# A change to a kernel

A Trainium2 kernel in raw Bass. Each change is traced through the code before it is run; then its result is given, and at the end why.

## The inputs

From the reference program:

~~~python
D_MODEL = 1024
BATCH = 1
SEQ = 256
DEPTH = 2
CTX_LEN = 256
GRID_W = 64
N_MIXERS = 4
ALPHA = (2 * DEPTH) ** 0.25
BETA = (8 * DEPTH) ** -0.25
LN_EPS = 1e-5
ATT_HEADS = 8
ATT_HEAD_DIM = D_MODEL // (2 * ATT_HEADS)
ROPE_THETA = 10000.0
Q_BLOCK = 128
POOL_WINDOWS = (2, 4, 8, 16)
POOL_GROUP = D_MODEL // len(POOL_WINDOWS)
FFT_GROUPS = 4
FFT_GROUP = D_MODEL // FFT_GROUPS
HY_BANDS = 16
HY_EMB = 2 * HY_BANDS + 1
HY_FILTER_HIDDEN = 64
HY_TARGET = 1e-2
HY_FAST = 0.3
HY_SLOW = 1.5
N_EXPERTS = 16
N_GROUPS = 4
EXPERTS_PER_GROUP = N_EXPERTS // N_GROUPS
TOP_K = 2
D_EXPERT = 1024
MOE_BLOCK = 256
kernel_name = "hybrid_diffusion_interleaved_moe_trunk"
_drawn_inputs = setup_inputs
def setup_inputs(seed: int = 0) -> dict:
    key = jax.random.key(seed)
    ks = list(jax.random.split(key, 40))
    f32 = jnp.float32
    def nrm(i, shape, s):
        return jax.random.normal(ks[i], shape, f32) * s
    nA, nB, nC, nD = n_layers_of(0), n_layers_of(1), n_layers_of(2), n_layers_of(3)
    D = D_MODEL
    return {
        "x": nrm(0, (BATCH, SEQ, D), 1.0),
        "c": nrm(1, (BATCH, D), 1.0),
        "ctx": nrm(2, (BATCH, CTX_LEN, D), 1.0),
        "c_ctx": nrm(3, (D,), 1.0),
        "mod_w": nrm(4, (DEPTH, D, 6 * D), 0.3 * D ** -0.5),
        "mod_b": nrm(5, (DEPTH, 6 * D), 0.02),
        "ln_g": 1.0 + nrm(6, (DEPTH, 2, D), 0.02),
        "ln_b": nrm(7, (DEPTH, 2, D), 0.02),
        "attn_wqkv": nrm(8, (nA, D, 3 * D), D ** -0.5),
        "attn_wo": nrm(9, (nA, D, D), BETA * D ** -0.5),
        "attn_lam": nrm(10, (nA, 4, ATT_HEAD_DIM), 0.1),
        "attn_subln": 1.0 + nrm(11, (nA, 2 * ATT_HEAD_DIM), 0.02),
        "pool_w": nrm(12, (nB, len(POOL_WINDOWS), POOL_GROUP, POOL_GROUP), BETA * POOL_GROUP ** -0.5),
        "pool_scale": 1.0 + nrm(13, (nB, D), 0.02),
        "fnet_w": nrm(14, (nC, D, D), BETA * D ** -0.5),
        "fnet_b": nrm(15, (nC, D), 0.02),
        "hy_win": nrm(16, (nD, D, 3 * D), D ** -0.5),
        "hy_bin": nrm(17, (nD, 3 * D), 0.02),
        "hy_conv_w": nrm(18, (nD, 3, 3 * D), 3 ** -0.5),
        "hy_conv_b": nrm(19, (nD, 3 * D), 0.02),
        "hy_f1": nrm(20, (nD, HY_EMB, HY_FILTER_HIDDEN), HY_EMB ** -0.5),
        "hy_fb1": nrm(21, (nD, HY_FILTER_HIDDEN), 0.02),
        "hy_f2": nrm(22, (nD, HY_FILTER_HIDDEN, HY_FILTER_HIDDEN), HY_FILTER_HIDDEN ** -0.5),
        "hy_fb2": nrm(23, (nD, HY_FILTER_HIDDEN), 0.02),
        "hy_f3": nrm(24, (nD, HY_FILTER_HIDDEN, 2 * D), 0.02),
        "hy_freq": 1.0 + nrm(25, (nD, HY_FILTER_HIDDEN), 0.02),
        "hy_skip": nrm(26, (nD, D), 0.1),
        "hy_wo": nrm(27, (nD, D, D), BETA * D ** -0.5),
        "hy_bo": nrm(28, (nD, D), 0.02),
        "router_w": nrm(29, (D, N_EXPERTS), D ** -0.5),
        "router_b": nrm(30, (N_EXPERTS,), 0.01),
        "moe_wg": nrm(31, (DEPTH, N_EXPERTS, D, D_EXPERT), D ** -0.5),
        "moe_wu": nrm(32, (DEPTH, N_EXPERTS, D, D_EXPERT), D ** -0.5),
        "moe_wd": nrm(33, (DEPTH, N_EXPERTS, D_EXPERT, D), BETA * D_EXPERT ** -0.5),
    }
def setup_inputs(seed=0):
    import zlib
    import numpy as np
    out = dict(_drawn_inputs(seed))
    spreads = {}
    factors = {}
    for name, (base, spread) in spreads.items():
        noise = np.random.default_rng([zlib.crc32(name.encode()), seed]).standard_normal(out[name].shape)
        drawn = base * np.exp(spread * noise) if base else spread * noise
        out[name] = __import__('jax').numpy.asarray(drawn.astype(out[name].dtype))
    for name, factor in factors.items():
        out[name] = (out[name] * factor).astype(out[name].dtype)
    return out
~~~

## The kernel

This version passes the check below. Parts that the changes do not touch are left out, as marked.

~~~python
import math
from contextlib import ExitStack
import concourse.bass as bass
from concourse import mybir
F32 = mybir.dt.float32
I32 = mybir.dt.int32
ALU = mybir.AluOpType
ACT = mybir.ActivationFunctionType
AX = mybir.AxisListType.X
P = 128
D = 1024
KT = D // P
TOK = 256
TT = TOK // P
NB = 512
HALF = D // 2
HEADS, HD = 8, 64
HPJ = 4
KEYS = 2 * TOK
KEYT = KEYS // P
NE, NG, EG = 16, 4, 4
SLOTS = 64
# ... lines 23 to 26 left out
SCALE = HD ** -0.5
NMOD = 6 * D // NB
# ... lines 29 to 31 left out
UNIT = 4096
# ... lines 33 to 41 left out
SUMS = [(0, m) for m in range(4, NMOD)] + [(1, m) for m in range(NMOD)]
SUMS0 = NMOD - 4
NSUM = len(SUMS)
EARLY_BC = [(0, m) for m in range(4, 10)]
# ... lines 46 to 48 left out
BC = [(0, m) for m in range(4)] + EARLY_BC + TAIL_BC[0, 12] + TAIL_BC[0, 13] + TAIL_BC[1, 12]
# ... lines 50 to 58 left out
GROUPS = [(kind, j, t) for j in range(2) for kind, n in (("q", 2), ("k", 4), ("v", 4)) for t in range(n)]
EVAC, _n = [], {"dve": 0, "act": 0}
for _kind, _j, _t in GROUPS:
    _e = "dve" if _kind == "q" or (_kind == "k" and _t < TT) else "act"
    EVAC.append((_e, _n[_e]))
    _n[_e] += 1
QK = [g for g, (kind, _, _) in enumerate(GROUPS) if kind != "v"]
# ... lines 66 to 77 stand in the diff
C_LT = C_PLUS + 1
C_END = C_LT + EG * EG
def constants():
    import numpy as np
    c = np.zeros((P, C_END), np.float32)
    i = np.arange(P)
# ... lines 84 to 93 left out
    half = HD // 2
# ... lines 95 to 99 left out
    q = HD // 4
    sign = np.repeat(np.array([-1, 1, -1, 1], np.float32), q)
    rope = np.stack([np.cos(ang), np.sin(ang) * sign], 1).astype(np.float32)
    rope = np.ascontiguousarray(rope.reshape(TT, P, 2 * HD).transpose(1, 0, 2).reshape(P, -1))
# ... lines 104 to 110 left out
def trunk(nc, x, c, ctx, c_ctx, mod_w, mod_b, ln_g, ln_b, attn_wqkv, attn_wo, attn_lam, attn_subln,
          pool_w, pool_scale, router_w, router_b, moe_wg, moe_wu, moe_wd, consts, rope, band, out):
    with ExitStack() as st:
        def sb(name, n, dt=F32, p=P):
            return st.enter_context(nc.sbuf_tensor(name, [p, n], dt))
        sems = {}
        def sem(name):
            if name not in sems:
                sems[name] = st.enter_context(nc.semaphore(name))
# ... lines 120 to 126 stand in the diff
        work = sb("work", 2 * D)
        cst = sb("cst", C_END)
        rows = [sb(f"rows{i}", NB, p=NMOD) for i in range(DEPTH)]
        modp = sb("modp", 2 * NB)
        pick = sb("pick", 2 * P, p=NMOD)
        rw = sb("rw", KT * NE)
        rb = sb("rb", NE)
        cs = sb("cs", KT * 32)
        stat = sb("stat", 16)
        mv = sb("mv", 4)
        small = sb("small", 6 * 2 * NE)
        pair = sb("pair", 2 * TT * NG * EG * EG)
        nchunk = sb("nchunk", 1, I32)
        ps = st.enter_context(nc.psum_tensor("ps", [P, 8, NB], F32))
        ident = cst[:, C_ID:C_ID + P]
        row_b, row_g = modp[0:NMOD, 0:NB], modp[0:NMOD, NB:2 * NB]
        def slot(s):
            return ring[:, s * UNIT:(s + 1) * UNIT]
        hT = ring[:, 4 * UNIT:5 * UNIT].rearrange("p (k t) -> p k t", k=KT)
# ... lines 146 to 152 stand in the diff
        nat = [h2[:, 0:NB], h2[:, NB:2 * NB]]
        rtmp = [h2[:, 2 * NB:3 * NB], h2[:, 3 * NB:4 * NB]]
        pr = [work[:, b * 2 * NB:(b + 1) * 2 * NB].rearrange("p (n k) -> p n k", n=2) for b in range(2)]
        att = [tra[:, b * NB:(b + 1) * NB] for b in range(2)]
        aT = [tra[:, (2 + b) * NB:(3 + b) * NB] for b in range(2)]
        oT = tra[:, :].rearrange("p (k t) -> p k t", k=KT)
        ropes = mod[:, 5 * D:5 * D + 256].rearrange("p (t c n) -> p t c n", t=TT, c=2)
        lamb = mod[:, 5 * D + 256:5 * D + 512]
        ltmp = mod[:, 5 * D + 512:5 * D + 640]
        mx = small[:, 0:4].rearrange("p (b n) -> p b n", b=2)
        nb = small[:, 4:8].rearrange("p (b n) -> p b n", b=2)
        sm = small[:, 8:12].rearrange("p (b n) -> p b n", b=2)
        rs = small[:, 12:16].rearrange("p (b n) -> p b n", b=2)
        rl = small[:, 16:18]
        ss = small[:, 32:48].rearrange("p (t h) -> p t h", t=TT)
        lam = small[:, 48:56]
        ors = small[:, 64:80].rearrange("p (t h) -> p t h", t=TT)
        subln = mod[:, 5 * D + 640:5 * D + 768]
# ... lines 171 to 193 left out
            return (v + SHIFT) % RING, v // RING + 1
        def landed(eng, v, turns=0):
            s, n = ring_slot(v)
            eng.wait_ge(sem(f"ring_loaded_{s}"), turns * (16 * GU // RING) + 16 * n)
        def used(eng, v, turns=0):
# ... lines 199 to 204 stand in the diff
                early_used(eng, (kind, j))
            else:
                eng.wait_ge(sem("qkv_done"), sum(1 for k2, _, t2 in GROUPS[:g + 1] if t2 != (1 if k2 == "q" else 3)))
        def mixed(eng, layer, t, h):
            if layer == 0:
# ... lines 210 to 213 left out
            elif (t, h) == (1, 1):
# ... lines 215 to 217 left out
        def tail(layer):
            v = LAYER_BASE[layer] + (TURNS - 1) * GU
            for kind, n in (TAIL0 if layer == 0 else [("e", 12 + j) for j in range(GRP)]):
                yield kind, n, v
                v += EU if kind == "e" else 1
        def walk(eng, layer, expert, broadcasts=None, pool_unit=None, others=None):
# ... lines 224 to 227 left out
            for kind, n, v in tail(layer):
                if kind == "e":
# ... lines 230 to 234 left out
                elif pool_unit is not None:
# ... lines 236 to 255 left out
        def _(sp):
            def load(dst, src, s):
                sp.dma_start(dst, src).then_inc(s, 16)
            for u, (kind, i) in enumerate(PHASE_A):
# ... lines 260 to 264 left out
                load(slot(s).rearrange("p (k n) -> p k n", k=KT), columns(w, n), sem(f"early_loaded_{s}"))
            def slot_free(v, turns=0):
                if isinstance(turns, int) and v < 2:
                    sp.wait_ge(sem("summed"), NSUM - 1 + v)
# ... lines 269 to 274 left out
            def load_expert(layer, e, v, turns=0):
                for n in range(EU):
# ... lines 277 to 279 left out
                    src = w[bass.ds(e, 1), (n % 2) * HALF:(n % 2 + 1) * HALF, :].rearrange("e (k p) n -> p (e k) n", p=P)
                    load(slot(s).rearrange("p (k n) -> p k n", k=4), src, sem(f"ring_loaded_{s}"))
            for layer in range(DEPTH):
# ... lines 283 to 289 left out
                def further_loads(last):
                    def body(n, e):
                        used(sp, last)
                        sp.wait_ge(sem(f"x{layer}_down"), n + 1)
                        for u in range(EU):
                            w = (moe_wg, moe_wu, moe_wd)[u // 2][layer]
                            src = w[bass.ds(e, 1), (u % 2) * HALF:(u % 2 + 1) * HALF, :]\
                                .rearrange("e (k p) n -> p (e k) n", p=P)
                            load(slot(u).rearrange("p (k n) -> p k n", k=4), src, sem(f"x{layer}_loaded"))
# ... lines 299 to 312 left out
            for t in range(TT):
                sp.wait_ge(sem("xl_done"), 3 * TT + t + 1)
                load(out[0, t * P:(t + 1) * P, :], xl[:, t * D:(t + 1) * D], sem("stored"))
# ... lines 316 to 327 left out
        def _(pe):
            mm = nc.tensor.matmul
            def bank(b, p0=0, p1=P, n0=0, n1=NB):
                return ps[p0:p1, b, n0:n1]
            def turn_blocks(b, src, n=4):
                for k in range(n):
                    last = nc.tensor.transpose(bank(b, 0, P, k * P, k * P + P), src[:, k * P:k * P + P], ident)
# ... lines 335 to 339 left out
            def broadcast(b, bk):
                pe.wait_ge(sem("pick_ready"), b + 1)
                layer = BC[b][0]
                mm(bank(bk), pick[0:NMOD, (b % 2) * P:(b % 2 + 1) * P], rows[layer][0:NMOD, :],
                   start=True, stop=True).then_inc(sem("bc_done"), 1)
# ... lines 345 to 350 left out
            for m in range(4):
                w = early(("mod", m))
                for r in range(2):
                    for g in range(4):
                        k = 4 * r + g
                        last = mm(bank(3 * (m % 2), 32 * g, 32 * g + 32), cs[:, 32 * k:32 * k + 32], w[:, k, :],
                                  start=(r == 0), stop=(r == 1), skip_group_check=True)
                last.then_inc(sem("unit_used"), 1)
# ... lines 359 to 363 left out
                for bk, c0 in ((1, C_SELL), (2, C_SELC)):
                    mm(bank(bk), cst[:, c0:c0 + P], modp[:, 0:NB], start=True, stop=False)
                    mm(bank(bk), pick[0:NMOD, (m % 2) * P:(m % 2 + 1) * P], rows[0][0:NMOD, :], start=False, stop=True)\
                        .then_inc(sem("bc_done" if bk == 1 else "modc_done"), 1)
            def row_sum(n):
                layer, m = SUMS[n]
                pe.wait_ge(sem("summed"), n + 1)
                if n == SUMS0:
                    pe.wait_ge(sem("rows_ready"), 1)
                mm(bank(7, 0, NMOD), cst[:, C_ROW + NMOD - 1 - m:C_ROW + 2 * NMOD - 1 - m],
                   modp[:, (n % 2) * NB:(n % 2 + 1) * NB], start=n in (0, SUMS0), stop=n in (SUMS0 - 1, NSUM - 1),
# ... lines 375 to 385 left out
            def out_of_psum(g):
                e, n = EVAC[g]
                pe.wait_ge(sem(f"qkv_out_{e}"), n + 1)
            def group(g):
                kind, j, t = GROUPS[g]
                w = early((kind, j))
                if g >= 2:
                    out_of_psum(g - 2)
                for k in range(KT):
                    last = mm(bank(g % 2), hT[:, k, t * P:t * P + P], w[:, k, :], start=(k == 0), stop=(k == KT - 1))
                last.then_inc(sem("unit_used" if t == (1 if kind == "q" else 3) else "qkv_done"), 1)
            def turn(g):
                if g in QK_N:
                    n = QK_N[g]
                    out_of_psum(g)
                    if n:
                        pe.wait_ge(sem("qkT_copied"), n)
                    turn_blocks(6, nat[n % 2]).then_inc(sem("qkT_done"), 1)
            for g in range(10):
                group(g)
                if g:
                    turn(g - 1)
                if g >= 2:
                    row_sum(g - 2)
# ... lines 410 to 420 stand in the diff
                if s:
                    pe.wait_ge(sem("aT_copied"), s)
                turn_blocks(4, att[s % 2]).then_inc(sem("aT_done"), 1)
            def values(s):
                j, t, h = STEPS[s]
                hh = HPJ * j + h
                pe.wait_ge(sem("aT_copied"), s + 1)
                out_of_psum(9 if j == 0 else 19)
                if s:
                    pe.wait_ge(sem("o_copied"), s)
                for k in range(KEYT):
                    last = mm(bank(5, 0, P, 0, P), aT[s % 2][:, k * P:k * P + P], vv[:, k, hh * P:hh * P + P],
# ... lines 433 to 440 stand in the diff
                        prev = i
                    elif kind == "r":
# ... lines 443 to 463 stand in the diff
                for b in range(2):
                    turn_blocks((6, 4)[t] + b, osb[:, t, b * NB:(b + 1) * NB]).then_inc(sem("oT_done"), 1)
                pe.wait_ge(sem("oT_copied"), 2 * (t + 1))
                for h in range(2):
                    for k in range(KT):
                        last = mm(bank(2 * t + h), oT[:, k, t * P:t * P + P], wo[h][:, k, :],
                                  start=(k == 0), stop=(k == KT - 1))
                    last.then_inc(sem("unit_used" if t else "mix_done"), 1)
            ROUTE = (4, 6, 5, 7)
            def route(layer):
                for part in range(2 * TT):
                    t, b = part // 2, part % 2
                    pe.wait_ge(sem("tokens_ready"), 2 * TT * layer + t + 1)
                    turn_blocks(ROUTE[part], h2[:, t * D + b * NB:t * D + (b + 1) * NB]).then_inc(sem("h2T_done"), 1)
                pe.wait_ge(sem("h2T_copied"), 4 * (layer + 1))
                for t in range(TT):
                    for k in range(KT):
                        last = mm(bank(4, 0, P, NE * t, NE * t + NE), h2T[:, k, t * P:t * P + P],
                                  rw[:, k * NE:(k + 1) * NE], start=(k == 0), stop=(k == KT - 1), skip_group_check=True)
                last.then_inc(sem("logits_done"), 1)
                pe.wait_ge(sem("sel_ready"), layer + 1)
                tri, one = cst[:, C_TRI:C_TRI + P], cst[:, C_ONE:C_ONE + P]
                for lhs, t, c, first, end in ((tri, 0, 0, 1, 1), (one, 0, 1, 1, 0), (tri, 1, 1, 0, 1),
                                              (one, 0, 2, 1, 0), (one, 1, 2, 0, 1)):
                    last = mm(bank(6, 0, P, NE * c, NE * c + NE), lhs, sel[:, t, :], start=bool(first), stop=bool(end),
                              skip_group_check=True)
                last.then_inc(sem("rank_done"), 1)
            def gather():
                for k in range(KT):
                    for t in range(TT):
                        last = mm(bank(6, 0, P, SLOTS * k, SLOTS * k + SLOTS),
                                  h2[:, t * D + k * P:t * D + k * P + P], sgat[:, t, :],
                                  start=(t == 0), stop=(t == TT - 1), skip_group_check=True)
                return last
            def two_halves(b, lhs, w, k0):
                for k in range(4):
                    for h in range(2):
                        last = mm(ps[SLOTS * h:SLOTS * h + SLOTS, b, :], lhs(k0 + k), w[:, k, h * NB:(h + 1) * NB],
                                  start=(k0 + k == 0), stop=(k0 + k == KT - 1), skip_group_check=True)
                return last
            def scatter(sw):
                for t in range(TT):
                    for h in range(2):
                        last = mm(bank(2 * t + h), sw[SLOTS * h:SLOTS * h + SLOTS, t * P:t * P + P],
                                  ysb[SLOTS * h:SLOTS * h + SLOTS, :], start=False, stop=True, skip_group_check=True)
                return last
# ... lines 510 to 514 left out
            for layer in range(DEPTH):
# ... lines 516 to 548 left out
                def broadcasts(what):
                    if (1, 0) in what:
# ... lines 551 to 553 left out
                        pe.wait_ge(sem("rows_ready"), DEPTH + 1)
# ... lines 555 to 559 left out
                def pool_unit(v):
# ... lines 561 to 566 left out
                    for g in range(4):
                        for k in range(2):
                            kk = 2 * g + k
                            for t in range(TT):
                                last = mm(bank(ROUTE[g], 0, P, k * TOK, (k + 1) * TOK),
                                          h2[:, t * D + kk * P:t * D + kk * P + P], bd[:, t, g, :],
                                          start=(t == 0), stop=(t == TT - 1), skip_group_check=True)
                        last.then_inc(sem("poolT_done"), 1)
                    for t in range(TT):
                        for h in range(2):
                            pe.wait_ge(sem("poolT_copied"), 2 * h + 2 if t == 0 else 4)
                            for g in (2 * h, 2 * h + 1):
                                for k in range(2):
                                    last = mm(bank(2 * t + h, 0, P, (g % 2) * TOK, (g % 2 + 1) * TOK),
                                              poolT[:, 2 * g + k, t * P:t * P + P], pw[:, 2 * g + k, :],
                                              start=(k == 0), stop=(k == 1), skip_group_check=True)
                            last.then_inc(sem("unit_used" if (t, h) == (1, 1) else "mix_done"), 1)
                def further_experts():
                    def body(n, e):
# ... lines 586 to 590 left out
                        for b in range(2):
                            for u in range(2):
                                last = two_halves(4 + b, lambda k: xT[0][:, k, :],
                                                  slot(2 * b + u).rearrange("p (k n) -> p k n", k=4), 4 * u)
                        last.then_inc(sem(f"x{layer}_up"), 1)
# ... lines 596 to 598 left out
                        for u in range(2):
                            last = two_halves(6, down_lhs, slot(4 + u).rearrange("p (k n) -> p k n", k=4), 4 * u)
                        last.then_inc(sem(f"x{layer}_down"), 1)
# ... lines 602 to 609 left out
        @block.scalar
        def _(act):
            def bank(b, n0=0, n1=NB):
                return ps[:, b, n0:n1]
            def load(dst, src, s):
                act.dma_start(dst, src).then_inc(sem(s), 16)
# ... lines 616 to 623 stand in the diff
            load_rows(0)
            load(xl[:, :].rearrange("p (t n) -> p t n", t=TT), x[0].rearrange("(t p) n -> p t n", p=P), "x_loaded")
            load(cin, ctx[0].rearrange("(t p) n -> p t n", p=P), "ctx_loaded")
            load(mod[:, 5 * D:5 * D + 256], rope, "attn_small_loaded")
            load(lamb, attn_lam[0].rearrange("a b -> (a b)").partition_broadcast(P), "attn_small_loaded")
            load(subln, attn_subln[0].partition_broadcast(P), "attn_small_loaded")
# ... lines 630 to 636 stand in the diff
            nc.scalar.activation(lam[:, 2:4], lam[:, 0:2], ACT.Exp).then_inc(sem("lam_exp"), 1)
            for part in range(2 * KEYT):
                i, b = part // 2, part % 2
                act.wait_ge(sem("hT_done"), part + 1)
                nc.scalar.copy(hT[:, 4 * b:4 * b + 4, i * P:i * P + P],
                               bank(4 + part % 4).rearrange("p (k t) -> p k t", k=4)).then_inc(sem("hT_copied"), 1)
            def evacuate(g):
                kind, j, t = GROUPS[g]
# ... lines 645 to 647 left out
                if kind == "v":
                    dst = vv[:, t, j * NB:(j + 1) * NB]
                else:
                    n = QK_N[g]
                    act.wait_ge(sem("qkT_done"), n - 1)
                    dst = nat[n % 2]
                nc.scalar.copy(dst, bank(g % 2)).then_inc(sem("qkv_out_act"), 1)
            def copy_turned(g):
# ... lines 656 to 670 stand in the diff
                        prev = i
# ... lines 672 to 686 stand in the diff
            act.wait_ge(sem("ss_ready"), 1)
            nc.scalar.activation(small[:, 64:80], small[:, 32:48], ACT.Sqrt).then_inc(sem("ostd_ready"), 1)
            for part in range(2 * TT):
                t, b = part // 2, part % 2
                act.wait_ge(sem("oT_done"), part + 1)
                nc.scalar.copy(oT[:, 4 * b:4 * b + 4, t * P:t * P + P],
# ... lines 693 to 697 left out
            def load_norms():
                act.wait_ge(sem("rows_cleared"), 1)
                two = lambda a: a.rearrange("(m n) -> m n", n=NB)
                for row, n in ((2 * SC1, 1), (2 * SC2, 2)):
                    load(row_g[row:row + 2, :], two(ln_g[n // 2, n % 2]), "joins_loaded")
                    load(row_b[row:row + 2, :], two(ln_b[n // 2, n % 2]), "joins_loaded")
                load(row_g[2 * G1:2 * G1 + 2, :], two(pool_scale[0]), "joins_loaded")
                act.wait_ge(sem("xl_done"), TT)
                load_ln(1)
            std(0)
            for layer in range(DEPTH):
                q0 = NE * layer
                for part in range(2 * TT):
                    t, b = part // 2, part % 2
                    act.wait_ge(sem("h2T_done"), 4 * layer + part + 1)
                    nc.scalar.copy(h2T[:, 4 * b:4 * b + 4, t * P:t * P + P],
# ... lines 714 to 716 left out
                for t in range(TT):
                    nc.scalar.activation(prob[:, t, :], prob[:, t, :], ACT.Exp, bias=col[:, t:t + 1],
                                         accum_out=col[:, 2 + t:3 + t]).then_inc(sem("rexp_done"), 1)
                act.wait_ge(sem("gather_done"), q0 + 1)
                nc.scalar.copy(work[:, 0:NB], bank(6)).then_inc(sem("xT_copied"), 1)
                if layer == 0:
                    load_norms()
                def expert(e, j, v, turns, last_one):
# ... lines 725 to 727 left out
                    if not last_one:
                        act.wait_ge(sem("gather_done"), q + 2)
                        b = (j + 1) % 2
                        nc.scalar.copy(work[:, b * NB:(b + 1) * NB], bank(6)).then_inc(sem("xT_copied"), 1)
                    used(act, v + 5, turns)
                    nc.scalar.copy(ysb, bank(6)).then_inc(sem("ys_copied"), 1)
                def pool_unit(v):
                    std(1)
                    for g in range(4):
                        act.wait_ge(sem("poolT_done"), g + 1)
                        nc.scalar.copy(work[:, g * NB:(g + 1) * NB], bank((4, 6, 5, 7)[g]))\
                            .then_inc(sem("poolT_copied"), 1)
                    act.wait_ge(sem("xl_done"), 2 * TT)
                    load_ln(2)
# ... lines 742 to 747 left out
                def broadcasts(what):
                    if layer == 1:
                        act.wait_ge(sem("xl_done"), 3 * TT)
                        load_ln(3)
# ... lines 752 to 754 left out
        def _(dve):
            v_ = nc.vector
            chain = [0]
            def link(ins):
                chain[0] += 1
                ins.then_inc(sem("dve_chain"), 1)
# ... lines 761 to 766 stand in the diff
            lv = lamb.rearrange("p (a b n) -> p a b n", a=2, b=2)
            link(v_.tensor_tensor(ltmp.rearrange("p (a n) -> p a n", a=2), lv[:, :, 0, :], lv[:, :, 1, :], ALU.mult))
            v_.tensor_reduce(lam[:, 0:2], ltmp.rearrange("p (a n) -> p a n", a=2), AX, ALU.add)\
                .then_inc(sem("lam_sums"), 1)
            link(v_.tensor_scalar(subln, subln, 1.0 - LAM_INIT, None, ALU.mult))
            dve.wait_ge(sem("lam_exp"), 1)
            link(v_.tensor_tensor(lam[:, 4:5], lam[:, 3:4], lam[:, 2:3], ALU.subtract))
            link(v_.tensor_scalar(lam[:, 5:6], lam[:, 4:5], -LAM_INIT, None, ALU.add))
# ... lines 775 to 785 left out
            def broadcast_out(b, bk):
                layer, m = BC[b]
                dve.wait_ge(sem("bc_done"), b + 1)
                one = 0.0 if layer == 1 or m // 2 in (SH1, SH2) else 1.0
                v_.tensor_scalar(mod[:, m * NB:(m + 1) * NB], bank(bk), one, None, ALU.add).then_inc(sem("mod_ready"), 1)
            dve.wait_ge(sem("consts_loaded"), 16)
            for m in range(4):
# ... lines 793 to 797 left out
                broadcast_out(m, 1)
                dve.wait_ge(sem("modc_done"), m + 1)
                v_.tensor_scalar(modc[:, m * NB:(m + 1) * NB], bank(2), 0.0 if m // 2 == SH1 else 1.0, None, ALU.add)\
                    .then_inc(sem("modc_ready"), 1)
            def unit_sum(n):
                dve.wait_ge(sem(f"sum_loaded_{n % 2}"), 16 * (n // 2 + 1))
                if n >= 2:
                    dve.wait_ge(sem("row_done"), n - 1)
                w = slot(2 + n % 2).rearrange("p (k n) -> p k n", k=KT)
                acc = modp[:, (n % 2) * NB:(n % 2 + 1) * NB]
                for k in range(KT):
                    ck = cs[:, 32 * k:32 * k + 1]
                    if k == 0:
                        ins = v_.tensor_scalar(acc, w[:, 0, :], ck, None, ALU.mult)
                    else:
                        ins = v_.scalar_tensor_tensor(out=acc, in0=w[:, k, :], scalar=ck, in1=acc, op0=ALU.mult,
                                                      op1=ALU.add)
                    if k < KT - 1:
                        link(ins)
                ins.then_inc(sem("summed"), 1)
            def rows_sum(layer):
                dve.wait_ge(sem("row_done"), (SUMS0, NSUM)[layer])
                dve.wait_ge(sem(f"rows_loaded_{layer}"), 16)
                r_ = rows[layer][0:NMOD, :]
                v_.tensor_tensor(r_, r_, ps[0:NMOD, 7, :], ALU.add).then_inc(sem("rows_ready"), 1)
# ... lines 823 to 826 left out
            for i in range(KEYT):
                src = xl[:, i * D:(i + 1) * D] if i < TT else cin[:, i - TT, :]
                mm_ = mod if i < TT else modc
                link(v_.tensor_tensor(hnat[:, i, :], src, mm_[:, D:2 * D], ALU.mult))
                v_.tensor_tensor(hnat[:, i, :], hnat[:, i, :], mm_[:, 0:D], ALU.add).then_inc(sem("hnat_ready"), 1)
            dve.wait_ge(sem("hnat_ready"), KEYT)
            def evacuate(g):
                if EVAC[g][0] != "dve":
                    return
                kind, j, t = GROUPS[g]
# ... lines 837 to 842 left out
                heads = 2 * HPJ
                src = bank(g % 2)
                c_ = ropes[:, t, 0, :].unsqueeze(1).to_broadcast([P, heads, HD])
                v_.tensor_tensor(rtmp[0].rearrange("p (h n) -> p h n", h=heads), src.rearrange("p (h n) -> p h n", h=heads),
                                 c_, ALU.mult)
                q4 = HD // 4
                view = src.rearrange("p (h a b n) -> p h a b n", h=heads, a=2, b=2)
                dst = rtmp[1].rearrange("p (h a b n) -> p h a b n", h=heads, a=2, b=2)
                sn = ropes[:, t, 1, :].rearrange("p (a b n) -> p a b n", a=2, b=2)
                for a in range(2):
                    for b in range(2):
                        last = v_.tensor_tensor(dst[:, :, a, b, :], view[:, :, a, 1 - b, :],
                                                sn[:, a, b, :].unsqueeze(1).to_broadcast([P, heads, q4]), ALU.mult)
                link(last)
                v_.tensor_tensor(nat[n % 2], rtmp[0], rtmp[1], ALU.add).then_inc(sem("qkv_out_dve"), 1)
            for g in range(10):
# ... lines 859 to 889 stand in the diff
            dve.wait_ge(sem("ostd_ready"), 1)
            link(v_.reciprocal(small[:, 64:80], small[:, 64:80]))
            for t in range(TT):
                o3 = osb[:, t, :].rearrange("p (h n) -> p h n", h=HEADS)
                link(v_.tensor_tensor(o3, o3, ors[:, t, :].unsqueeze(2).to_broadcast([P, HEADS, P]), ALU.mult))
                v_.tensor_tensor(o3, o3, subln.unsqueeze(1).to_broadcast([P, HEADS, P]), ALU.mult)\
                    .then_inc(sem("o_normed"), 1)
            def fuse(shift, scale):
# ... lines 898 to 906 stand in the diff
                link(v_.tensor_scalar(r_, r_, cst[0:NMOD, C_PLUS:C_PLUS + 1], None, ALU.add))
                v_.tensor_tensor(row_b, row_b, r_, ALU.mult).then_inc(sem("terms_ready"), 1)
                dve.wait_ge(sem("terms_ready"), 1)
                link(v_.tensor_tensor(r_, r_, row_g, ALU.mult))
                dve.wait_ge(sem("terms_moved"), 1)
                v_.tensor_tensor(r_, r_, ps[0:NMOD, 7, :], ALU.add).then_inc(sem("rows_ready"), 1)
            def deepnorm(n, ready, gate, shift=None, scale=None):
                def tokens(t):
                    z = xl[:, t * D:(t + 1) * D]
                    for h in range(2):
                        c0, c1 = h * NB, (h + 1) * NB
                        ready(t, h)
                        y = h2[:, t * D + c0:t * D + c1]
                        link(v_.tensor_tensor(y, bank(2 * t + h), mod[:, gate * D + c0:gate * D + c1], ALU.mult))
                        link(v_.scalar_tensor_tensor(out=z[:, c0:c1], in0=z[:, c0:c1], scalar=ALPHA, in1=y,
                                                     op0=ALU.mult, op1=ALU.add))
                        link(v_.bn_stats(stat[:, 6 * h:6 * h + 6], z[:, c0:c1]))
                    link(v_.bn_aggr(mv[:, 0:2], stat[:, 0:12]))
                    v_.tensor_scalar(mv[:, 2:3], mv[:, 1:2], EPS, None, ALU.add).then_inc(sem("var_ready"), 1)
                    dve.wait_ge(sem("std_ready"), TT * n + t + 1)
                    link(v_.reciprocal(mv[:, 2:3], mv[:, 3:4]))
                    link(v_.tensor_scalar(z, z, mv[:, 0:1], mv[:, 2:3], ALU.subtract, ALU.mult))
                    if scale is not None:
                        hh = h2[:, t * D:(t + 1) * D]
                        link(v_.tensor_tensor(hh, z, mod[:, scale * D:(scale + 1) * D], ALU.mult))
                        v_.tensor_tensor(hh, hh, mod[:, shift * D:(shift + 1) * D], ALU.add)\
                            .then_inc(sem("tokens_ready"), 1)
                for t in range(TT):
                    tokens(t)
                    if scale is None:
                        stream(n, t)
# ... lines 938 to 945 stand in the diff
                                            ALU.is_equal)
                if s_gat is not None:
                    last.then_inc(s_gat, 1)
                if n_gat is not None:
                    n_gat()
                for t in range(TT):
                    last = v_.tensor_scalar(ssc[:, t, :], io[:, 0:P], small[:, bass.ds(e + (128 + NE * t), 1)],
                                            small[:, bass.ds(e + (64 + NE * t), 1)], ALU.is_equal, ALU.mult)
                last.then_inc(s_sc, 1)
            iota = cst[:, C_IOTA:C_IOTA + P]
            def route(layer):
# ... lines 957 to 959 left out
                link(v_.tensor_tensor(prob, bank(4, 0, TT * NE).rearrange("p (t e) -> p t e", t=TT),
                                      rb[:, :].unsqueeze(1).to_broadcast([P, TT, NE]), ALU.add))
                link(v_.tensor_reduce(col[:, 0:2], prob, AX, ALU.max))
                v_.tensor_scalar(col[:, 0:2], col[:, 0:2], -1.0, None, ALU.mult).then_inc(sem("rmax_ready"), 1)
                dve.wait_ge(sem("rexp_done"), TT * (layer + 1))
                link(v_.reciprocal(col[:, 2:4], col[:, 2:4]))
                link(v_.tensor_tensor(prob, prob, col[:, 2:4].unsqueeze(2).to_broadcast([P, TT, NE]), ALU.mult))
# ... lines 967 to 973 left out
                link(v_.tensor_tensor(pb, pb, lt.unsqueeze(1).to_broadcast(g8), ALU.mult))
                link(v_.tensor_tensor(pa, pa, pb, ALU.add))
                link(v_.tensor_reduce(rt, pa, AX, ALU.add))
                link(v_.tensor_scalar(sel, rt, float(2), None, ALU.is_lt))
                link(v_.tensor_tensor(wgt, sel, prob, ALU.mult))
                link(v_.tensor_reduce(gs, small[:, 64:96].rearrange("p (g j) -> p g j", j=EG), AX, ALU.add))
                link(v_.tensor_reduce(col[:, 4:6], gs, AX, ALU.max))
# ... lines 981 to 983 left out
                link(v_.tensor_tensor(pc, gs.unsqueeze(2).to_broadcast(g2_), lt.unsqueeze(1).to_broadcast(g2_), ALU.mult))
                link(v_.tensor_reduce(gt2, pc, AX, ALU.add))
                link(v_.scalar_tensor_tensor(out=gs, in0=gt2, scalar=0.0, in1=gs, op0=ALU.is_equal, op1=ALU.mult))
                ge = small[:, 160:168].unsqueeze(2).to_broadcast([P, TT * NG, EG])
                sg, wg_ = (small[:, a:a + 32].rearrange("p (g j) -> p g j", j=EG) for a in (32, 64))
                v_.tensor_tensor(sg, sg, ge, ALU.mult).then_inc(sem("sel_ready"), 1)
                link(v_.tensor_tensor(wg_, wg_, ge, ALU.mult))
                link(v_.tensor_reduce(col[:, 6:8], wgt, AX, ALU.add))
                link(v_.reciprocal(col[:, 6:8], col[:, 6:8]))
# ... lines 993 to 999 left out
                for n in range(1, TOK // SLOTS):
                    last = v_.tensor_scalar(col[:, 3 + n:4 + n], col[:, 8:9], float(n * SLOTS), None, ALU.is_gt)
# ... lines 1002 to 1008 left out
            for layer in range(DEPTH):
# ... lines 1010 to 1017 left out
                def expert(e, j, v, turns, last_one):
# ... lines 1019 to 1024 left out
                    v_.tensor_tensor(hmid, bank(4), sig, ALU.mult).then_inc(sem("silu_ready"), 1)
                    dve.wait_ge(sem("silu_ready"), q + 1)
                    used(dve, v + 3, turns)
                    v_.tensor_tensor(hmid, hmid, bank(5), ALU.mult).then_inc(sem("h_ready"), 1)
# ... lines 1029 to 1047 left out
                def further_experts():
# ... lines 1049 to 1053 left out
                    def body(n, e):
# ... lines 1055 to 1062 left out
                        v_.tensor_tensor(hmid, bank(4), sig, ALU.mult).then_inc(sem(x_ + "silu"), 1)
                        dve.wait_ge(sem(x_ + "silu"), n + 1)
                        v_.tensor_tensor(hmid, hmid, bank(5), ALU.mult).then_inc(sem(x_ + "h"), 1)
# ... lines 1066 to 1080 left out
def kernel(**inputs):
# ... lines 1082 to 1088 left out
    for name, a in given.items():
        arrays[f"in_{name}"] = a
        args.append(nc.dram_tensor(f"in_{name}", a.shape, mybir.dt.from_np(a.dtype), kind="ExternalInput").ap())
    args.append(nc.dram_tensor("out_latent", (1, TOK, D), F32, kind="ExternalOutput").ap())
# ... lines 1093 to 1095 left out
~~~

## The check

Each version is built for the chip and then run in the instruction-level simulator with its race detector on. The run must end, and the outputs must be finite and agree with the reference within bounds. A version can fail by a data race, a semaphore race, a deadlock, NaN or inf, wrong values, a read of memory that it has not written, or a refusal by the build. The simulator fills memory that was never written with NaN and refuses most reads of bytes that still belong to an earlier tile.

## Change 1, to the kernel above

~~~diff
--- before.py
+++ after.py
@@ -66,12 +66,13 @@
 QK_N = {g: n for n, g in enumerate(QK)}
 STEPS = [(j, t, h) for j in range(2) for t in range(TT) for h in range(HPJ)]
 NS = len(STEPS)
-FILL = {0: [("g", 10), ("g", 11)], 8: [("g", 19)]}
-FILL.update({s: [("g", 11 + s)] for s in range(1, 8)})
+FILL = {s: [] for s in range(NS + 3)}
+for _s in range(10):
+    FILL[_s].append(("g", 10 + _s))
 for _s in range(12):
-    FILL.setdefault(_s, []).append(("r", 8 + _s))
+    FILL[_s].append(("r", 8 + _s))
 for _s in range(6):
-    FILL.setdefault(9 + _s, []).append(("b", 4 + _s))
+    FILL[12 + _s // 2].append(("b", 4 + _s))
 C_ID, C_TRI, C_ONE, C_IOTA, C_SELL, C_SELC = (P * i for i in range(6))
 C_ROW = 6 * P
 C_PLUS = C_ROW + 2 * NMOD - 1
@@ -120,7 +121,8 @@
             return sems[name]
         ring = sb("ring", RING * UNIT)
         mod = sb("mod", 6 * D)
-        lng, lnb = sb("lng", D), sb("lnb", D)
+        ln = sb("ln", 2 * D)
+        lng, lnb = ln[:, 0:D], ln[:, D:2 * D]
         xl = sb("xl", TT * D)
         h2 = sb("h2", TT * D)
         tra = sb("tra", 2 * D)
@@ -146,7 +148,7 @@
         kT = ring[:, 5 * UNIT:6 * UNIT].rearrange("p (h t) -> p h t", h=HEADS)
         vv = ring[:, 6 * UNIT:7 * UNIT].rearrange("p (t n) -> p t n", t=KEYT)
         hnat = ring[:, 6 * UNIT:7 * UNIT].rearrange("p (t n) -> p t n", t=KEYT)
-        qT = ring[:, 7 * UNIT:7 * UNIT + 2048].rearrange("p (h t) -> p h t", h=HEADS)
+        qT = [a.rearrange("p (n h t) -> p n h t", n=2, h=HPJ) for a in (ring[:, 7 * UNIT:7 * UNIT + 2048], ln[:, :])]
         osb = ring[:, 7 * UNIT + 2048:8 * UNIT].rearrange("p (t n) -> p t n", t=TT)
         cin = ring[:, 7 * UNIT + 2048:8 * UNIT].rearrange("p (t n) -> p t n", t=TT)
         modc = h2[:, 0:2 * D]
@@ -199,6 +201,8 @@
             eng.wait_ge(sem("unit_used"), turns * GU + (NA + v + 1))
         def early_used(eng, unit):
             eng.wait_ge(sem("unit_used"), A_POS[unit] + 1)
+        def score_bank(s):
+            return 0 if s >= 10 and s % 2 == 0 else 2
         def group_done(eng, g):
             kind, j, t = GROUPS[g]
             if t == (1 if kind == "q" else 3):
@@ -410,11 +414,15 @@
             def scores(s):
                 j, t, h = STEPS[s]
                 pe.wait_ge(sem("qkT_copied"), 6 * (j + 1))
-                if s:
-                    pe.wait_ge(sem("exp_done"), 2 * s)
+                pe.wait_ge(sem("q_cleared"), 2)
+                if s == 10:
+                    out_of_psum(18)
+                    out_of_psum(19)
+                elif s:
+                    pe.wait_ge(sem("exp_done"), 2 * (s if s < 10 else s - 1))
                 for n in range(2):
-                    last = mm(bank(2 + n), qT[HD * n:HD * n + HD, HPJ * j + h, t * P:t * P + P],
-                              kT[HD * n:HD * n + HD, HPJ * j + h, :], start=True, stop=True)
+                    last = mm(bank(score_bank(s) + n), qT[j][:, n, h, t * P:t * P + P],
+                              kT[:, HPJ * j + h, :], start=True, stop=True)
                 last.then_inc(sem("scores_done"), 1)
             def turn_probs(s):
                 pe.wait_ge(sem("att_ready"), s + 1)
@@ -433,8 +441,8 @@
                               start=(k == 0), stop=(k == KEYT - 1))
                 last.then_inc(sem("pv_done"), 1)
             prev = 9
-            for s in range(NS + 2):
-                for kind, i in FILL.get(s, []):
+            for s in range(NS + 3):
+                for kind, i in FILL[s]:
                     if kind == "g":
                         group(i)
                         turn(prev)
@@ -443,21 +451,20 @@
                         row_sum(i)
                     else:
                         if i == 4:
-                            out_of_psum(18)
-                            out_of_psum(19)
-                            pe.wait_ge(sem("rows_ready"), 1)
+                            pe.wait_ge(sem("qkT_copied"), len(QK))
+                        elif i == 5:
+                            pe.wait_ge(sem("rows_ready"), 2)
                         else:
                             pe.wait_ge(sem("mod_ready"), i - 1)
-                        broadcast(i, i % 2)
+                        broadcast(i, 6 + i % 2)
                 if s < NS:
                     scores(s)
-                if 1 <= s <= NS:
-                    turn_probs(s - 1)
-                if s >= 2:
-                    values(s - 2)
+                if 2 <= s < NS + 2:
+                    turn_probs(s - 2)
+                if s >= 3:
+                    values(s - 3)
             wo = [early(("wo", i)) for i in range(2)]
             pe.wait_ge(sem("mod_ready"), 4 + len(EARLY_BC))
-            pe.wait_ge(sem("rows_ready"), 2)
             pe.wait_ge(sem("o_copied"), NS)
             for t in range(TT):
                 pe.wait_ge(sem("o_normed"), t + 1)
@@ -616,8 +623,8 @@
             def load_rows(layer):
                 load(rows[layer][0:NMOD, :], mod_b[layer].rearrange("(m n) -> m n", n=NB), f"rows_loaded_{layer}")
             def load_ln(n):
-                load(lng[:, :], ln_g[n // 2, n % 2].partition_broadcast(P), "ln_loaded")
-                load(lnb[:, :], ln_b[n // 2, n % 2].partition_broadcast(P), "ln_loaded")
+                load(lng, ln_g[n // 2, n % 2].partition_broadcast(P), "ln_loaded")
+                load(lnb, ln_b[n // 2, n % 2].partition_broadcast(P), "ln_loaded")
             load(crow[0:KT], c.rearrange("a (k p) -> (a k) p", p=P), "c_loaded")
             load(crow[KT:2 * KT], c_ctx.rearrange("(k p) -> k p", p=P), "c_loaded")
             load(cst[:, :], consts, "consts_loaded")
@@ -630,7 +637,6 @@
             load(rw[:, :].rearrange("p (k n) -> p k n", k=KT), router_w.rearrange("(k p) n -> p k n", p=P), "router_loaded")
             load(rb[:, :], router_b.partition_broadcast(P), "router_loaded")
             load_rows(1)
-            load_ln(0)
             act.wait_ge(sem("c_loaded"), 32)
             nc.scalar.activation(csig, crow, ACT.Sigmoid).then_inc(sem("csig_ready"), 1)
             act.wait_ge(sem("lam_sums"), 1)
@@ -656,15 +662,21 @@
                 if g in QK_N:
                     kind, j, t = GROUPS[g]
                     act.wait_ge(sem("qkT_done"), QK_N[g] + 1)
-                    dst = (qT if kind == "q" else kT)[:, HPJ * j:HPJ * (j + 1), t * P:t * P + P]
-                    nc.scalar.copy(dst, bank(6).rearrange("p (h t) -> p h t", h=HPJ)).then_inc(sem("qkT_copied"), 1)
+                    src = bank(6).rearrange("p (h t) -> p h t", h=HPJ)
+                    if kind == "k":
+                        last = nc.scalar.copy(kT[:, HPJ * j:HPJ * (j + 1), t * P:t * P + P], src)
+                    else:
+                        for n in range(2):
+                            last = nc.scalar.copy(qT[j][HD * n:HD * n + HD, n, :, t * P:t * P + P],
+                                                  src[HD * n:HD * n + HD])
+                    last.then_inc(sem("qkT_copied"), 1)
             for g in range(10):
                 evacuate(g)
                 if g:
                     copy_turned(g - 1)
             prev = 9
-            for s in range(NS + 2):
-                for kind, i in FILL.get(s, []):
+            for s in range(NS + 3):
+                for kind, i in FILL[s]:
                     if kind == "g":
                         evacuate(i)
                         copy_turned(prev)
@@ -672,15 +684,18 @@
                 if s < NS:
                     act.wait_ge(sem("nb_ready"), s + 1)
                     for n in range(2):
-                        nc.scalar.activation(pr[s % 2][:, n, :], bank(2 + n), ACT.Exp, bias=nb[:, s % 2, n:n + 1],
-                                             scale=SCALE, accum_out=sm[:, s % 2, n:n + 1]).then_inc(sem("exp_done"), 1)
-                if 1 <= s <= NS:
-                    act.wait_ge(sem("aT_done"), s)
-                    nc.scalar.copy(aT[(s - 1) % 2], bank(4)).then_inc(sem("aT_copied"), 1)
-                if s >= 2:
-                    j, t, h = STEPS[s - 2]
+                        nc.scalar.activation(pr[s % 2][:, n, :], bank(score_bank(s) + n), ACT.Exp,
+                                             bias=nb[:, s % 2, n:n + 1], scale=SCALE,
+                                             accum_out=sm[:, s % 2, n:n + 1]).then_inc(sem("exp_done"), 1)
+                    if s == NS - 1:
+                        load_ln(0)
+                if 2 <= s < NS + 2:
+                    act.wait_ge(sem("aT_done"), s - 1)
+                    nc.scalar.copy(aT[s % 2], bank(4)).then_inc(sem("aT_copied"), 1)
+                if s >= 3:
+                    j, t, h = STEPS[s - 3]
                     hh = HPJ * j + h
-                    act.wait_ge(sem("pv_done"), s - 1)
+                    act.wait_ge(sem("pv_done"), s - 2)
                     nc.scalar.activation(bank(5, P, 2 * P), bank(5, 0, P), ACT.Square,
                                          accum_out=ss[:, t, hh:hh + 1]).then_inc(sem("o_squared"), 1)
                     nc.scalar.copy(osb[:, t, hh * P:hh * P + P], bank(5, 0, P)).then_inc(sem("o_copied"), 1)
@@ -761,6 +776,9 @@
                 dve.wait_ge(sem("dve_chain"), chain[0])
             def bank(b, n0=0, n1=NB):
                 return ps[:, b, n0:n1]
+            for q_ in qT:
+                v_.memset(q_[HD:P, 0, :, :], 0.0)
+                v_.memset(q_[0:HD, 1, :, :], 0.0).then_inc(sem("q_cleared"), 1)
             dve.wait_ge(sem("csig_ready"), 1)
             v_.tensor_tensor(crow, crow, csig, ALU.mult).then_inc(sem("crow_ready"), 1)
             dve.wait_ge(sem("attn_small_loaded"), 48)
@@ -859,31 +877,36 @@
                 evacuate(g)
                 unit_sum(g)
             rows_sum(0)
-            for s in range(NS):
-                for kind, i in FILL.get(s, []):
+            for s in range(NS + 1):
+                for kind, i in FILL[s]:
                     if kind == "g":
                         evacuate(i)
                     elif kind == "b":
                         picker(i, BC[i][1]).then_inc(sem("pick_ready"), 1)
                         if i > 4:
-                            broadcast_out(i - 1, (i - 1) % 2)
-                if s == 12:
+                            broadcast_out(i - 1, 6 + (i - 1) % 2)
+                if s < NS:
+                    b = s % 2
+                    dve.wait_ge(sem("scores_done"), s + 1)
+                    link(v_.tensor_reduce(mx[:, b, :], ps[:, score_bank(s):score_bank(s) + 2, :], AX, ALU.max))
+                    v_.tensor_scalar(nb[:, b, :], mx[:, b, :], -SCALE, None, ALU.mult).then_inc(sem("nb_ready"), 1)
+                if s:
+                    b = (s - 1) % 2
+                    dve.wait_ge(sem("exp_done"), 2 * s)
+                    link(v_.reciprocal(rs[:, b, :], sm[:, b, :]))
+                    link(v_.tensor_tensor(rl[:, b:b + 1], rs[:, b, 1:2], lam[:, 5:6], ALU.mult))
+                    link(v_.tensor_scalar(pr[b][:, 1, :], pr[b][:, 1, :], rl[:, b:b + 1], None, ALU.mult))
+                    if s >= 3:
+                        dve.wait_ge(sem("aT_done"), s - 2)
+                    v_.scalar_tensor_tensor(out=att[b], in0=pr[b][:, 0, :], scalar=rs[:, b, 0:1], in1=pr[b][:, 1, :],
+                                            op0=ALU.mult, op1=ALU.add).then_inc(sem("att_ready"), 1)
+                if 10 + s < NSUM:
+                    unit_sum(10 + s)
+                if s == 11:
                     rows_sum(1)
                     v_.memset(row_b, 0.0)
                     v_.memset(row_g, 1.0).then_inc(sem("rows_cleared"), 1)
-                b = s % 2
-                dve.wait_ge(sem("scores_done"), s + 1)
-                link(v_.tensor_reduce(mx[:, b, :], ps[:, 2:4, :], AX, ALU.max))
-                v_.tensor_scalar(nb[:, b, :], mx[:, b, :], -SCALE, None, ALU.mult).then_inc(sem("nb_ready"), 1)
-                dve.wait_ge(sem("exp_done"), 2 * s + 2)
-                link(v_.reciprocal(rs[:, b, :], sm[:, b, :]))
-                link(v_.tensor_tensor(rl[:, b:b + 1], rs[:, b, 1:2], lam[:, 5:6], ALU.mult))
-                link(v_.tensor_scalar(pr[b][:, 1, :], pr[b][:, 1, :], rl[:, b:b + 1], None, ALU.mult))
-                v_.scalar_tensor_tensor(out=att[b], in0=pr[b][:, 0, :], scalar=rs[:, b, 0:1], in1=pr[b][:, 1, :],
-                                        op0=ALU.mult, op1=ALU.add).then_inc(sem("att_ready"), 1)
-                if 10 + s < NSUM:
-                    unit_sum(10 + s)
-            broadcast_out(3 + len(EARLY_BC), (3 + len(EARLY_BC)) % 2)
+            broadcast_out(3 + len(EARLY_BC), 6 + (3 + len(EARLY_BC)) % 2)
             dve.wait_ge(sem("o_copied"), NS)
             dve.wait_ge(sem("o_squared"), NS)
             v_.tensor_scalar(small[:, 32:48], small[:, 32:48], 1.0 / P, EPS, ALU.mult, ALU.add).then_inc(sem("ss_ready"), 1)
@@ -898,9 +921,9 @@
                 dve.wait_ge(sem("ln_loaded"), 32)
                 sc_, sh_ = mod[:, scale * D:(scale + 1) * D], mod[:, shift * D:(shift + 1) * D]
                 z = h2[:, 0:D]
-                link(v_.tensor_tensor(z, sc_, lnb[:, :], ALU.mult))
+                link(v_.tensor_tensor(z, sc_, lnb, ALU.mult))
                 link(v_.tensor_tensor(sh_, sh_, z, ALU.add))
-                link(v_.tensor_tensor(sc_, sc_, lng[:, :], ALU.mult))
+                link(v_.tensor_tensor(sc_, sc_, lng, ALU.mult))
             def join_rows():
                 dve.wait_ge(sem("joins_loaded"), 5 * 16)
                 r_ = rows[1][:, :]
@@ -938,8 +961,8 @@
             def stream(n, t):
                 dve.wait_ge(sem("ln_loaded"), 32 * (n + 1))
                 z = xl[:, t * D:(t + 1) * D]
-                link(v_.tensor_tensor(z, z, lng[:, :], ALU.mult))
-                v_.tensor_tensor(z, z, lnb[:, :], ALU.add).then_inc(sem("xl_done"), 1)
+                link(v_.tensor_tensor(z, z, lng, ALU.mult))
+                v_.tensor_tensor(z, z, lnb, ALU.add).then_inc(sem("xl_done"), 1)
             def slots_of(e, io, s_gat, s_sc, n_gat=None):
                 for t in range(TT):
                     last = v_.tensor_scalar(sgat[:, t, :], io[:, 0:SLOTS], small[:, bass.ds(e + (128 + NE * t), 1)], None,
~~~

### Trace

**Step 1. The hunks.**
- `FILL`: groups 10..19 at trips 0..9, row sums 8..19 at trips 0..11, broadcasts 4..9 in pairs at trips 12, 13, 14.
- `ln`: one tensor of 2D, with `lng` and `lnb` as its halves.
- `qT`: two views [P, n=2, h=4, t=256], one in ring slot 7 and one over `ln`.
- `score_bank`: banks 0/1 for even s >= 10, else 2/3.
- PE: `scores` contracts 128 rows and waits on `q_cleared`; broadcasts move to banks 6/7; probabilities lag by 2 and values by 3; one `rows_ready` wait is removed.
- ACT: `load_ln(0)` moves behind exp 15; q copies are split in halves; lags shift.
- DVE: memsets of `qT`; attention lags one trip; `rows_sum(1)` at s=11.
- Remaining hunks: `lng[:, :]` becomes `lng`, and likewise `lnb`.

**Step 2. Shapes and operands of `qT`.** 2·4·256 = 2048, which fits both `7 * UNIT + 2048` and `ln` (2D = 2048). The memsets zero rows 64..127 of n=0 and rows 0..63 of n=1; ACT fills `qT[j][HD * n:HD * n + HD, n, ...]`, the other halves. The matmul has 128 rows on both sides, and `kT` has all 128 rows written. For n=0 the zero rows cancel the second half of k, so the sum equals the old 64-row product. Every byte read is written: for each j, two t columns cover t = 0..255. Total space is unchanged.

**Step 3. Are the zeros ordered before use?** The second memset of each view increments `q_cleared`, reaching 2, and PE waits for 2. The earlier memset is in front on the same strict FIFO queue (the Trainium skill's PSUM page calls VectorE strict FIFO). ACT's writes touch other partitions, so no order is needed with them. PE also waits `qkT_copied` 6(j+1). Nothing printed uses the low half of slot 7 earlier (`cin` starts 2048 higher). The definition of `crow` is left out, so an alias there cannot be checked.

**Step 4. Does `load_ln(0)` overwrite q too early?** ACT issues it at s=15, after `nb_ready` 16, which DVE raises after `scores_done` 16. All score matmuls that read `ln` have therefore finished. Before them PE waited for `qkT_copied` 12 and `q_cleared` 2, so the earlier writes are finished too. `fuse` still waits `ln_loaded` 32, and this is the first pair of loads, so the count holds.

**Step 5. Score banks.** s=9 uses bank 2 and waits `exp_done` 18, freeing step 8. s=10 uses bank 0: groups 18 and 19 last occupied banks 0 and 1, and `out_of_psum(18)` and `out_of_psum(19)` close that. s=11 uses bank 2 and waits 20, so step 9 is done. s=12 uses bank 0 and waits 22, so step 10 is done. s=15 waits 28, so step 13 is done. Exp is preceded by the DVE maximum through `nb_ready`, so both readers are covered. The output projection on banks 0..3 follows `o_copied` 16.

**Step 6. Softmax buffers under the lag.** At DVE trip s, `nb[:, s%2]` is rewritten; exp s-2 was waited for in trip s-1 by `exp_done` 2(s-1). ACT rewrites `pr[s%2]` and `sm` after `nb_ready` s+1, which follows attention s-2 in DVE order (trip s-1). `att[(s-1)%2]` was last read by turn s-3; the new `aT_done` s-2 covers exactly that. At s=16: `aT_done` 14, turn 13, same parity as 15.

**Step 7. `aT`, bank 4, bank 5.** ACT trip s writes `aT[s % 2]` for step s-2. Its last reader is values(s-4), whose `pv_done` s-3 ACT waited for in trip s-1. Turn i waits `aT_copied` i before bank 4; values(i) waits `o_copied` i before bank 5. At s=18 values(15) runs and ACT waits `pv_done` 16; `FILL` has keys through 18. The ranges agree.

**Step 8. Broadcasts on banks 6 and 7.** Bank 6 last held transposes; i=4 waits `qkT_copied` 12. Bank 7 held row sums; i=5 waits `rows_ready` 2, raised after DVE read that bank. i=6 waits `mod_ready` 5, the release of i=4; i=7 waits 6. The lost `rows_ready` 1 wait is covered by `row_sum(8)`, earlier on PE. After the loop `mod_ready` 10 guards banks 6/7 before the output transposes. `picker(i)` rewrites half i%2 after `broadcast_out(i-2)` saw `bc_done`, so PE had read it.

**Step 9. Can trips 12..14 lock?** DVE trip 12: picker 4, picker 5, then `broadcast_out(4)` waiting `bc_done` 5. PE trip 12: broadcast 4 needs `pick_ready` 5; broadcast 5 needs `pick_ready` 6 and `rows_ready` 2, given in DVE trip 11. Then scores(12). DVE trip 11 needs `scores_done` 12, `exp_done` 22 and `row_done` 20, whose last sum is in PE trip 11's fill. Trip 13 repeats this: picker 6 precedes `broadcast_out(5)`. No cycle appears.

**Step 10. Group trips.** s=0: group 10, row sum 8. s=1: group 11, turn 10 needing DVE's evacuation from trip 0. s=6: turn 15, then ACT's copy, so scores(8) finds 12. s=9: group 19; values(8) runs at s=11. ACT's evacuation 14 (n=10) needs `qkT_done` 9, given by turn 12 in PE trip 3. `row_sum(8+s)` needs `unit_sum(8+s)`, done in DVE trip s-2; `unit_sum(10+s)` needs `row_done` 9+s, given in PE trip s. `rows_cleared` comes after `row_done` 20, so `modp` is free.

**Step 11. Does the later group schedule starve SP?** Groups 11..19 now run one trip later, while unit sums keep their trips. SP's phase-A loads are one in-order stream, and the placement of sum loads among weight loads is left out. If an early sum's load stood behind a weight load that waits for a late group, a cycle could arise: with sum 16 behind `("wo", 1)`, PE at s=8 would wait in `row_sum(16)` before group 19. The printed lines do not establish that order, so this stays a possibility.

**Step 12. Forecast.** No printed line yields a fault. The riskiest new access is the DMA over `ln` while it serves as `qT[1]`; `act.wait_ge(sem("nb_ready"), s + 1)` at s=15 closes it. Residual risks are an unseen SP order (a hang) and an unseen alias of slot 7 (a race). The version is expected to pass.

Verdict before the run: it passes the check (chance of passing: 84 in 100).

### Result

The version passed the check.

## Why change 1 passed

A near version failed with a data race:

~~~text
RaceCondition: Single-core race (core 0)
WRITE(tra) without proper synchronization with prior op READ(tra) which is PE instruction #448, but this WRITE is only synchronized with PE instructions through #447.
Prior Instruction I-1354 :  PE Matmult wait:S[aT_copied]>=13 out=[dt.float32@ps_set+2048:[[4096, 128], [1, 128]]] in=[dt.float32@cst_set:[[808, 128], [1, 128]], dt.float32@tra_set+512:[[2048, 128], [1, 128]]] start_tensor_calc=True stop_tensor_calc=True is_transpose=True tile_size=(128, 128) tile_position=(0, 0) 
[cut]
~~~

From that version to this one:

~~~diff
--- before.py
+++ after.py
@@ -897,4 +897,6 @@
                     link(v_.tensor_tensor(rl[:, b:b + 1], rs[:, b, 1:2], lam[:, 5:6], ALU.mult))
                     link(v_.tensor_scalar(pr[b][:, 1, :], pr[b][:, 1, :], rl[:, b:b + 1], None, ALU.mult))
+                    if s >= 3:
+                        dve.wait_ge(sem("aT_done"), s - 2)
                     v_.scalar_tensor_tensor(out=att[b], in0=pr[b][:, 0, :], scalar=rs[:, b, 0:1], in1=pr[b][:, 1, :],
                                             op0=ALU.mult, op1=ALU.add).then_inc(sem("att_ready"), 1)
~~~

The place easiest to break is the rewrite of `att[b]`, two buffers in `tra`. After the change, VectorE trip s writes step s-1's attention there, while the buffer's last reader is TensorE's `turn_probs(s-3)`, issued in trip s-1 after `scores(s-1)`.

Up to s=15, `dve.wait_ge(sem("scores_done"), s + 1)` already orders the write: `scores(s)` follows that turn on TensorE, and the Trainium skill's tensor-engine page says matmuls complete in program order. At s=16 the `if s < NS:` block is skipped. `exp_done` 32 reaches back only to `scores(15)`, which precedes turn 13 in its trip. `dve.wait_ge(sem("aT_done"), s - 2)`, value 14, closes exactly that gap.

The near version lacks only this wait. Its message names a transpose waiting `aT_copied>=13`, so turn 13, reading `tra_set+512`, the start of `att[1]`. The write is synchronized only through #447, likely the last matmul of `scores(15)`, and the read is #448. The message does not print the writer; `att[1]` at s=16 is the likely one.

The kernel before the change waited for `exp_done` at `2 * s + 2`, behind `scores(s)`, which already followed turn s-2, that buffer's reader there. The rule that a rewrite must wait for the buffer's last reader comes from the message and the code.

On a chip. No chip run of this version is shown, and a pass in the simulator leaves that open.

The trace in hindsight. The forecast was right. Step 6 decided it: it paired the write of `att[(s-1)%2]` with turn s-3, and took s=16 as its example, `aT_done` 14 for turn 13. It did not say that trips below 16 were already covered by `scores_done`.



The result settles for this run the doubt of step 11, the load order on the sync queue: it did not hang. It also settles step 3's doubt over an alias of slot 7, since no race was reported. Both had rested on left-out lines.

To carry over. When a pipelined loop gains a lag and a draining trip, find for each double-buffered write the wait that covers its last reader, and check that wait again in the draining trip, where guarded waits such as `scores_done` drop out.
